# A change to a kernel

A Trainium2 kernel in raw Bass. Each change is traced through the code before it is run; then its result is given, and at the end why.

## The inputs

From the reference program:

~~~python
D_MODEL = 1024
BATCH = 1
SEQ = 512
DEPTH = 2
HEAD_DIM = 64
BLOCK = 128
A_HEADS = 8
A_KV = 2
WINDOW = 128
B_HEADS = 8
B_KV = 2
GRID_W = 64
C_WIDTH = 512
C_GROUPS = 4
C_GROUP_DIM = C_WIDTH // C_GROUPS
CHUNK = 128
N_BRANCH = 3
BRANCH_WIDTH = 512
ROPE_THETA = 10000.0
MEM_LEN = 256
X_HEADS = 4
X_HEAD_DIM = 128
X_WIDTH = X_HEADS * X_HEAD_DIM
D_FF = 2816
CONV_W = 3
ALPHA = (2 * DEPTH) ** 0.25
BETA = (8 * DEPTH) ** -0.25
LN_EPS = 1e-5
RMS_EPS = 1e-6
A_Q_W = A_HEADS * HEAD_DIM
A_KV_W = A_KV * HEAD_DIM
B_Q_W = B_HEADS * HEAD_DIM
B_KV_W = B_KV * HEAD_DIM
IN_SIZES = (A_Q_W, A_KV_W, A_KV_W, B_Q_W, B_KV_W, B_KV_W, 2 * C_WIDTH, N_BRANCH * D_MODEL)
D_IN = sum(IN_SIZES)
EPS = 1e-6
D_FF_2 = 4 * D_MODEL
N_EVEN = (DEPTH + 1) // 2
N_ODD = DEPTH // 2
BLOCK_Q = 128
REL_BUCKETS = 32
REL_MAX_DIST = 128
N_BIAS_HEADS = 8
SSD_D_INNER = D_MODEL
SSD_HEAD_DIM = 64
SSD_HEADS = SSD_D_INNER // SSD_HEAD_DIM
SSD_GROUPS = 4
SSD_STATE = 128
SSD_CONV = 4
RET_HEADS = 4
def setup_inputs(seed=0):
    out = dict(first_inputs(seed))
    for name, value in second_inputs(seed + 1).items():
        if name != "x":
            out[name + "_2"] = value
    return out
def setup_inputs(seed=0):
    import zlib
    import numpy as np
    out = dict(_drawn_inputs(seed))
    spreads = {}
    factors = {'b_gate': 4.392,
     'a_sink': 24.671,
     'b_q_gain': 8.0,
     'b_k_gain': 8.0,
     'c_ln_g': 8.0,
     'c_ln_b': 8.0,
     'c_bs': 8.0,
     'f_conv_b': 4.881,
     'e_conv_b_2': 5.837,
     'e_D_2': 16.477,
     'o_sinks_2': 8.0}
    for name, (base, spread) in spreads.items():
        noise = np.random.default_rng([zlib.crc32(name.encode()), seed]).standard_normal(out[name].shape)
        drawn = base * np.exp(spread * noise) if base else spread * noise
        out[name] = jnp.asarray(drawn.astype(out[name].dtype))
    for name, factor in factors.items():
        out[name] = (out[name] * factor).astype(out[name].dtype)
    return out
~~~

## The kernel

This version passes the check below. Parts that the changes do not touch are left out, as marked.

~~~python
from contextlib import ExitStack
import math
import numpy as np
import concourse.bass as bass
from concourse import mybir
ALU = mybir.AluOpType
ACT = mybir.ActivationFunctionType
AX = mybir.AxisListType.X
F32 = mybir.dt.float32
F32R = mybir.dt.float32r
ds = bass.ds
P = 128
S = 512
D = 1024
KD = D // P
NB = S // P
# ... lines 17 to 24 left out
NEG = -1.0e30
# ... lines 26 to 29 left out
TT = 24
# ... lines 31 to 84 left out
def build(nc, a, out, bias_dram):
    ctx = ExitStack()
    with ctx:
        def sb(name, shape, dt=F32):
            return ctx.enter_context(nc.sbuf_tensor(name, shape, dt))
        W32 = sb("w_raw", [P, WRING, WMAX * P])
        WH = sb("w_high", [P, HRING, HWIDE], F32R)
        WL = sb("w_low", [P, HRING, HWIDE], F32R)
        X = sb("x_t", [P, KD, S])
        XH = sb("x_high", [P, KD, S], F32R)
        XL = sb("x_low", [P, KD, S], F32R)
        with nc.sbuf_tensor("rounded_tiles", [P, TT, S], F32R) as TR:
# ... lines 97 to 106 stand in the diff
        RF = sb("plain_tiles", [P, RT, S])
        mask = sb("mask", [P, 3 * P])
        diag = sb("diag", [P, P])
        zero = sb("zero", [P, 1])
        prm = sb("params", [P, 112])
        PB = sb("second_params", [P, 267])
        st = sb("stats", [P, 64])
        scale_rows = sb("scales", [P, P])
        MD = sb("modulations", [P, 96])
        G = ctx.enter_context(nc.psum_tensor("gemm", [P, 2, S], F32))
        Q = ctx.enter_context(nc.psum_tensor("scores", [P, 4, S], F32))
        O = ctx.enter_context(nc.psum_tensor("outs", [P, 2, S], F32))
# ... lines 119 to 122 left out
        sem = {n: ctx.enter_context(nc.semaphore(n)) for n in names}
# ... lines 124 to 126 left out
        class Engine:
            def __init__(self, kind, eng, waits):
# ... lines 129 to 139 left out
                self.seen = Seen([(n, 16 if "landed" in n or n == "out_stored" else 1) for n in waits])
            def tick(self, name, by=1):
                self.ticks[name] += by
                return self.ticks[name]
# ... lines 144 to 172 left out
        def unit(me, w, K, src, bank, cols=P, N=S, ready=None, begin=True, end=True, between=None):
            s, landed = fetch(me, w, K * cols, cols)
# ... lines 175 to 185 left out
                            me.pe.wait_ge(sem["dve_step"], ready[k])
# ... lines 187 to 225 left out
                        me.pe.wait_ge(sem["dve_step"], ready[k])
# ... lines 227 to 236 left out
        def long_unit(me, w, K, src, bank, ready=None, between=None):
            first = WMAX
            unit(me, w[:, 0:first, :], first, src, bank, ready=ready, end=False, between=between)
            return unit(me, w[:, first:K, :], K - first, lambda k: src(first + k), bank,
                        ready=ready and ready[first:], begin=False)
# ... lines 242 to 244 left out
                me.dve.sem_inc(sem["bank_free"], 1)
# ... lines 246 to 263 left out
        def mm(me, o, l, r, start=True, stop=True):
            return me.eng.matmul(o, l, r, start=start, stop=stop)
# ... lines 266 to 271 left out
                me.sp.wait_ge(sem["dve_step"], max(made, free))
# ... lines 273 to 281 left out
        def bc(ap, n):
            return ap.unsqueeze(1).broadcast_to([ap.shape[0], n, ap.shape[1]])
# ... lines 284 to 308 left out
        def softmax(me, maps, nk, scale, bias, pm, sink=None, nmap=4):
# ... lines 310 to 350 left out
        def turn(me, pm, pt, nkb, nmap=4):
# ... lines 352 to 389 left out
                    me.dve.wait_ge(sem["dve_step"], free)
                    me.dve.wait_ge(sem["act_step"], me.c_ready)
                    if i:
                        me.dve.wait_ge(sem["dve_step"], me.mod_turned)
                    me.dve.tensor_scalar(acc, W32[:, s_, :], c_act[:, 0:1], None, ALU.mult).then_inc(sem["dve_step"], 1)
                else:
                    me.dve.wait_ge(sem["dve_step"], me.mod_last)
                    me.dve.scalar_tensor_tensor(acc, W32[:, s_, :], c_act[:, k:k + 1], acc, ALU.mult,
                                                ALU.add).then_inc(sem["dve_step"], 1)
# ... lines 399 to 403 left out
                    me.dve.wait_ge(sem["dve_step"], read)
                    me.dve.transpose(turned, acc).then_inc(sem["dve_step"], 1)
                    if i >= KD:
                        me.dve.wait_ge(sem["pe_step"], me.mod_summed)
                    me.dve.wait_ge(sem["dve_step"], me.mod_turned)
                    me.dve.reduce_sum(T2[:, 6, 0:32], turned.rearrange("p (t j) -> p t j", j=32),
                                      AX).then_inc(sem["dve_step"], 1)
# ... lines 411 to 415 left out
                me.pe.wait_ge(sem["dve_step"], me.mod_folded)
                for q in range(4):
                    last = mm(me, Q[32 * q:32 * q + 32, 0, 0:8], M["fold"][:, 0:32], T2[:, 6, q:32:4])
                last.then_inc(sem["pe_step"], 1)
            if me.dve:
                me.dve.wait_ge(sem["pe_step"], me.mod_summed)
                me.dve.tensor_copy(MD[:, n:n + 8], Q[:, 0, 0:8]).then_inc(sem["dve_step"], 1)
# ... lines 423 to 429 left out
                me.dve.wait_ge(sem["dve_step"], start - 1)
                me.dve.sem_inc(sem["dve_step"], 1)
            if me.act:
                me.act.wait_ge(sem["dve_step"], start)
# ... lines 434 to 466 left out
                        me.act.wait_ge(sem["dve_step"], mul[q - 2])
                    me.act.wait_ge(sem["unit_done"], done)
                    me.act.activation(acc, o, ACT.Identity, bias=c["f_conv_b"][:, tile:tile + 1],
                                      scale=kc[1]).then_inc(sem["act_step"], 1)
                left, right = me.tick("dve_step"), me.tick("dve_step")
                if me.dve:
                    me.dve.wait_ge(sem["act_step"], first)
                    me.dve.scalar_tensor_tensor(acc[:, 1:S], o[:, 0:S - 1], kc[0], acc[:, 1:S], ALU.mult,
                                                ALU.add).then_inc(sem["dve_step"], 1)
                    me.dve.wait_ge(sem["dve_step"], left)
                    me.dve.scalar_tensor_tensor(acc[:, 0:S - 1], o[:, 1:S], kc[2], acc[:, 0:S - 1], ALU.mult,
                                                ALU.add).then_inc(sem["dve_step"], 1)
# ... lines 479 to 485 left out
                    me.act.wait_ge(sem["dve_step"], ready[0])
                    me.act.activation(ga, ga, ACT.Gelu).then_inc(sem["act_step"], 1)
                mul[q] = me.tick("dve_step")
                if me.dve:
                    me.dve.wait_ge(sem["act_step"], gelu)
                    me.dve.wait_ge(sem["dve_step"], ready[1])
                    me.dve.tensor_tensor(h, ga, gb, ALU.mult).then_inc(sem["dve_step"], 1)
# ... lines 493 to 496 left out
                    me.act.wait_ge(sem["dve_step"], mul[q])
                    me.act.activation(hi, h, ACT.Copy).then_inc(sem["act_step"], 1)
                low[q] = me.tick("dve_step")
                if me.dve:
                    me.dve.wait_ge(sem["act_step"], high[q])
                    me.dve.tensor_tensor(lo, h, hi.bitcast(F32), ALU.subtract).then_inc(sem["dve_step"], 1)
# ... lines 503 to 527 left out
                        me.dve.wait_ge(sem["act_step"], me.x_done)
                        me.dve.scalar_tensor_tensor(X[:, j, :], X[:, j, :], scale, G[:, j % 2, :], ALU.mult,
                                                    ALU.add).then_inc(sem["dve_step"], 1)
# ... lines 531 to 548 left out
                me.dve.wait_ge(sem["pe_step"], me.part_mean)
                me.dve.wait_ge(sem["dve_step"], after)
                me.dve.tensor_tensor(X[:, j, :], X[:, j, :], O[:, 0, :], ALU.subtract).then_inc(sem["dve_step"], 1)
            me.square_made[j] = me.tick("act_step")
            if me.act:
                me.act.wait_ge(sem["dve_step"], moved)
                me.act.activation(norm_square(j), X[:, j, :], ACT.Square).then_inc(sem["act_step"], 1)
# ... lines 556 to 563 left out
                        me.dve.wait_ge(sem["dve_step"], added)
                        me.dve.tensor_tensor(total if j == first - 1 else O[:, 0, :],
                                             X[:, 0, :] if j == 1 else O[:, 0, :],
                                             X[:, j, :], ALU.add).then_inc(sem["dve_step"], 1)
# ... lines 568 to 570 left out
                        me.dve.wait_ge(sem["dve_step"], summed)
                        me.dve.tensor_scalar(total, total, KD / first, None, ALU.mult).then_inc(sem["dve_step"], 1)
# ... lines 573 to 577 left out
                    me.dve.wait_ge(sem["dve_step"], moved)
                    me.dve.tensor_tensor(total, X[:, first, :] if j == first + 1 else total,
                                         X[:, j, :], ALU.add).then_inc(sem["dve_step"], 1)
# ... lines 581 to 583 left out
                me.pe.wait_ge(sem["dve_step"], me.part_total)
# ... lines 585 to 595 left out
                    me.dve.wait_ge(sem["act_step"], me.square_made[j])
                    if j > 1:
                        me.dve.wait_ge(sem["dve_step"], me.squares_total - 1)
                    me.dve.tensor_tensor(total, total, norm_square(j), ALU.add).then_inc(sem["dve_step"], 1)
        def square_sums(me, first, last, added=None):
# ... lines 601 to 603 left out
                        me.pe.wait_ge(sem["dve_step"], added)
# ... lines 605 to 607 left out
                    me.pe.wait_ge(sem["act_step"], me.square_made[j])
# ... lines 609 to 614 left out
                    done.then_inc(sem["pe_step"], 1)
# ... lines 616 to 621 left out
                    me.act.wait_ge(sem["pe_step"], me.squares_read[j - 4])
                me.act.activation(sq, tile, ACT.Square).then_inc(sem["act_step"], 1)
# ... lines 624 to 629 left out
                    me.pe.wait_ge(sem["act_step"], me.squares_made[i])
# ... lines 631 to 633 left out
                    last.then_inc(sem["pe_step"], 1)
# ... lines 635 to 643 left out
                me.act.wait_ge(sem["dve_step"], added)
                if j >= 4:
                    me.act.wait_ge(sem["dve_step"], me.branch_total[j - 3])
                me.act.activation(sq, Y[:, j, :], ACT.Square).then_inc(sem["act_step"], 1)
# ... lines 648 to 650 left out
                    me.dve.wait_ge(sem["act_step"], made)
                    if j > 1:
                        me.dve.wait_ge(sem["dve_step"], me.branch_total[j - 1])
# ... lines 654 to 827 left out
            def keys(first, last):
                for j in range(first, last):
                    memory_unit(me, l, j, j % 2)
# ... lines 831 to 1185 left out
        def mixer(me, l):
# ... lines 1187 to 1327 left out
            for j in range(4):
# ... lines 1329 to 1332 left out
                if me.act:
                    me.act.wait_ge(sem["dve_step"], scaled)
                    me.act.activation(V[:, j, :], V[:, j, :], ACT.Identity, bias=c["c_ln_b"][:, j:j + 1],
                                      scale=c["c_ln_g"][:, j:j + 1]).then_inc(sem["act_step"], 1)
# ... lines 1337 to 1362 left out
            for g in range(4):
                turned = me.tick("pe_step")
# ... lines 1365 to 1393 left out
            def c_gated(g):
                gated = me.tick("dve_step")
# ... lines 1396 to 1415 left out
            scored, turned, kept, valued, split, biased_at, made_exp, diag_made = {}, {}, {}, {}, {}, {}, {}, {}
            b_ready = {}
            def place(s):
                i = s % 16
                blk, pr = i // 4, i % 4
                lo_, hi_ = (max(blk - 1, 0), min(blk + 2, NB)) if s < 16 else (0, NB)
                return blk, pr, pr // 2, lo_, hi_ - lo_
            def scores(s):
                blk, pr, g, kb, nkb = place(s)
                qt, kd = (Aq, Ak) if s < 16 else (Bq, Bk)
                scored[s] = me.tick("pe_step")
                if me.pe:
# ... lines 1428 to 1434 left out
                    if s == 16:
                        me.pe.wait_ge(sem["dve_step"], max(b_ready["q"], b_ready["scale"]))
                        me.pe.wait_ge(sem["keys_landed"], b_ready["k"])
                    for m in range(2):
                        last = mm(me, Q[:, 2 * (s % 2) + m, 0:nkb * P],
                                  qt[64 * m:64 * m + 64, pr, blk * P:(blk + 1) * P],
                                  kd[64 * m:64 * m + 64, g, kb * P:(kb + nkb) * P])
                    last.then_inc(sem["pe_step"], 1)
            def peak(s):
                blk, pr, g, kb, nkb = place(s)
# ... lines 1445 to 1462 stand in the diff
                        me.dve.tensor_reduce(nm, logits, AX, ALU.max, negate=True).then_inc(sem["dve_step"], 1)
                        me.dve.wait_ge(sem["dve_step"], steps[0])
                        me.dve.tensor_tensor(nm, nm, rq[:, blk, 2 * pr:2 * pr + 2], ALU.mult).then_inc(sem["dve_step"], 1)
                made_exp[s] = [me.tick("act_step") for _ in range(3 if s < 16 else 2)]
                if me.act:
                    me.act.wait_ge(sem["dve_step"], steps[-1])
# ... lines 1469 to 1475 stand in the diff
                                              accum_out=sm[:, m:m + 1]).then_inc(sem["act_step"], 1)
                    if s < 16:
                        me.act.activation(sk, sk, ACT.Exp).then_inc(sem["act_step"], 1)
            def inverse(s):
                at = 8 * (s % 2)
                sm, sk = st[:, at + 2:at + 4], st[:, at + 4:at + 6]
                summed = me.tick("dve_step") if s < 16 else None
                rec = me.tick("dve_step")
                if me.dve:
                    me.dve.wait_ge(sem["act_step"], made_exp[s][-1])
                    if s < 16:
                        me.dve.tensor_tensor(sm, sm, sk, ALU.add).then_inc(sem["dve_step"], 1)
                        me.dve.wait_ge(sem["dve_step"], summed)
                    me.dve.reciprocal(sm, sm).then_inc(sem["dve_step"], 1)
                    me.dve.wait_ge(sem["dve_step"], rec)
                diag_made[s] = [me.tick("dve_step") for _ in range(2)]
                if me.dve:
                    for m in range(2):
                        p_ = T2[:, 2 * (s % 2) + m, 0:place(s)[4] * P]
                        me.dve.tensor_scalar(p_, p_, sm[:, m:m + 1], None, ALU.mult).then_inc(sem["dve_step"], 1)
            def turn_over(s):
                blk, pr, g, kb, nkb = place(s)
# ... lines 1498 to 1512 left out
            def values(s):
                blk, pr, g, kb, nkb = place(s)
# ... lines 1515 to 1782 left out
        def mlp(me, layer, tables=None):
# ... lines 1784 to 1816 left out
            def down(first, last):
                split_at = [low[q] for q in range(first, last)]
                for j in range(KD):
                    make = unit if last - first <= KD else long_unit
                    done = make(me, w2[first * P:last * P, j * P:(j + 1) * P].rearrange("(k p) n -> p k n", p=P),
                                last - first, lambda k: ring(first + k), j % 2,
                                ready=split_at if j == 0 else None)
# ... lines 1824 to 1846 left out
        def even(me):
# ... lines 1848 to 1870 left out
            def conv_first(j, done, bank):
                first = me.tick("act_step")
                if me.act:
                    me.act.wait_ge(sem["unit_done"], done)
                    me.act.activation(T[:, j, :], G[:, bank, :], ACT.Identity, bias=cb_[:, j:j + 1],
                                      scale=cw[:, 48 + j:49 + j]).then_inc(sem["act_step"], 1)
# ... lines 1877 to 1907 left out
            def cross_products(g, free):
                cb_read[g], crossed[g] = me.tick("pe_step"), me.tick("dve_step")
                if me.pe:
                    me.pe.wait_ge(sem["act_step"], max(convolved[8 + g], convolved[12 + g]))
                    if free is not None:
                        me.pe.wait_ge(sem["dve_step"], free[0])
                        me.pe.wait_ge(sem["act_step"], free[1])
# ... lines 1915 to 1922 left out
            def plain_in(dst, done, bank, free=None, scale=1.0):
                made = me.tick("act_step")
                if me.act:
                    if free is not None:
                        me.act.wait_ge(sem[free[0]], free[1])
                    me.act.wait_ge(sem["unit_done"], done)
# ... lines 1929 to 1938 stand in the diff
            selected = me.tick("dve_step")
            if me.dve:
                me.dve.wait_ge(sem["bias_stored"], me.bias_out)
                for hh in range(2):
# ... lines 1943 to 1949 left out
            biased, negative, exped, logged, soft_made, dA = (me.tick("dve_step"), me.tick("dve_step"),
# ... lines 1951 to 1957 left out
            if me.act:
                me.act.wait_ge(sem["dve_step"], negative)
                me.act.activation(soft, soft, ACT.Exp).then_inc(sem["act_step"], 1)
                me.act.wait_ge(sem["act_step"], exped)
                me.act.activation(soft, soft, ACT.Ln, bias=M["ones"][0:16, 0:1]).then_inc(sem["act_step"], 1)
# ... lines 1963 to 1973 left out
            flipped, natural = me.tick("pe_step"), me.tick("dve_step")
# ... lines 1975 to 2015 left out
            kt = lambda h: T[:, (17, 19)[h % 2], :]
            vraw = T[:, 23, :]
            vn = lambda h: T[:, 21 + h % 2, :].rearrange("p (c f) -> p c f", c=NB)
            bias = lambda h: T2[:, 7 - h % 2, :]
            spread_in, exps, mults, read, y_made, gated, stat = {}, {}, {}, {}, {}, {}, {}
            landed = {}
# ... lines 2022 to 2059 left out
            def decays(p, hh):
                E, tmp = ebuf[p % 2][:, 1280 * hh:1280 * hh + 1280], ebuf[p % 2][:, 2560 + 512 * hh:3072 + 512 * hh]
                exps[p, hh] = me.tick("act_step", 10)
                if me.act:
# ... lines 2064 to 2066 left out
                    for cs in range(NB):
                        for cl in range(cs, NB):
# ... lines 2069 to 2071 left out
                            me.act.activation(E[:, at:at + P], src[:, cl * P:(cl + 1) * P], ACT.Exp,
                                              bias=seg[cl - cs][:, h:h + 1]).then_inc(sem["act_step"], 1)
# ... lines 2074 to 2099 left out
            def squared(p):
                made = me.tick("act_step")
                if me.act:
                    me.act.wait_ge(sem["dve_step"], gated[p])
# ... lines 2104 to 2123 left out
            def hankel_in(h, free):
                landed["bias", h] = me.tick("hankel", 16)
                r = bias_dram[0, h:h + 1]
                if me.act:
# ... lines 2128 to 2148 stand in the diff
                if kind == "z":
                    return next_unit(n * P)
                return next_unit(Q0 + "qkv".index(kind) * D + n * P)
            for p in range(8):
# ... lines 2153 to 2160 left out
                for n, (kind, j) in enumerate(UNITS[p]):
# ... lines 2162 to 2178 left out
                    if kind in "qkv":
                        landed[kind, j] = plain_in({"q": qt, "k": kt, "v": lambda h: vraw}[kind](j), done, bank,
                                                   ("act_step", exps[7, 1]) if kind == "v" else ("dve_step", mults[5, 1]),
                                                   0.125 if kind == "q" else 1.0)
                for tile in pending:
                    conv_silu(*tile)
                if made is not None:
# ... lines 2186 to 2195 stand in the diff
            pt = lambda s: T2[:, 4 + s % 2, :]
            spare = lambda s: 2 * ((s - 1) % 2) + 1
            spare_free = {}
            scored, peaked, exped, mixed, turned, kept, valued, pend, added = ({} for _ in range(9))
            hd, sq, tmp = T[:, 20, :], T[:, 0, :], T[:, 1, :]
            heads_high = lambda h: R[:, 16 + h, :] if h < 4 else TR[:, 4 + 2 * (h - 4), :] if h < 6 else R[:, h - 4, :]
            heads_low = lambda h: R[:, 20 + h, :] if h < 4 else TR[:, 5 + 2 * (h - 4), :] if h < 6 else R[:, h, :]
            turned_v, ready, norms = {}, {}, {}
            def scores(s):
                h, blk, nk = place(s)
                scored[s] = me.tick("pe_step")
# ... lines 2207 to 2241 stand in the diff
                sm, r1 = st[:, at + 2:at + 4], st[:, at + 4:at + 5]
                rec, second, scaled, mixed[s] = (me.tick("dve_step") for _ in range(4))
                if me.dve:
                    me.dve.wait_ge(sem["act_step"], exped[s])
                    me.dve.reciprocal(sm, sm).then_inc(sem["dve_step"], 1)
                    me.dve.wait_ge(sem["dve_step"], rec)
                    me.dve.tensor_tensor(r1, sm[:, 1:2], lam, ALU.mult).then_inc(sem["dve_step"], 1)
                    me.dve.tensor_scalar(pm(s)[:, 0, 0:nk], pm(s)[:, 0, 0:nk], sm[:, 0:1], None,
                                         ALU.mult).then_inc(sem["dve_step"], 1)
                    me.dve.wait_ge(sem["dve_step"], scaled)
                    me.dve.scalar_tensor_tensor(pm(s)[:, 0, 0:nk], pm(s)[:, 1, 0:nk], r1, pm(s)[:, 0, 0:nk], ALU.mult,
                                                ALU.add).then_inc(sem["dve_step"], 1)
            def turn_over(s):
                h, blk, nk = place(s)
# ... lines 2256 to 2262 left out
                if me.act:
                    me.act.wait_ge(sem["pe_step"], turned[s])
                    if s >= 2:
                        me.act.wait_ge(sem["pe_step"], valued[s - 2])
                    me.act.activation(pt(s)[:, 0:nk], maps(s)[:, 0, 0:nk], ACT.Copy).then_inc(sem["act_step"], 1)
            def values(s):
                h, blk, nk = place(s)
                valued[s] = me.tick("pe_step")
                if me.pe:
                    me.pe.wait_ge(sem["act_step"], max(kept[s], turned_v[h], norms.get(("kept", h - 2), 0)))
                    if h == 1 and blk == 0:
                        me.pe.wait_ge(sem["dve_step"], ready["ssd"][-1])
                    for b in range(blk + 1):
                        last = mm(me, O[:, h % 2, blk * P:(blk + 1) * P], vn(h)[:, b, :], pt(s)[:, b * P:(b + 1) * P],
                                  b == 0, b == blk)
                    last.then_inc(sem["pe_step"], 1)
            def turn_v(h, s):
                bank = spare(s)
                flipped, turned_v[h] = me.tick("pe_step"), me.tick("act_step")
                if me.pe:
                    me.pe.wait_ge(sem["act_step"], max(landed["v", h], exped.get(s - 1, 0)))
                    for b in range(NB):
                        last = me.pe.transpose(Q[:, bank, b * P:(b + 1) * P], vraw[:, b * P:(b + 1) * P], M["ident"])
                    last.then_inc(sem["pe_step"], 1)
                landed["vfree"] = flipped
                if me.act:
                    me.act.wait_ge(sem["pe_step"], flipped)
                    me.act.activation(vn(h).rearrange("p c f -> p (c f)"), Q[:, bank, :],
                                      ACT.Copy).then_inc(sem["act_step"], 1)
                spare_free[s] = ("act_step", turned_v[h])
            def head_out(h):
                norms["kept", h], norms["sq", h] = me.tick("act_step"), me.tick("act_step")
                if me.act:
# ... lines 2296 to 2298 left out
                    me.act.activation(hd, O[:, h % 2, :], ACT.Copy).then_inc(sem["act_step"], 1)
# ... lines 2300 to 2350 left out
            def out_unit(j, row, K, src, wait):
                bank = count[0] % 2
                count[0] += 1
                return unit(me, wo[row:row + K * P, j * P:(j + 1) * P].rearrange("(k p) n -> p k n", p=P), K, src, bank,
                            ready=wait), bank
# ... lines 2356 to 2367 left out
            def issue(s):
                h, blk, nk = place(s)
# ... lines 2370 to 2385 left out
            def empty(s):
                for kind, n, done, bank in pend[s]:
# ... lines 2388 to 2391 left out
                    else:
                        landed[kind, n] = plain_in({"q": qt, "k": kt}[kind](n), done, bank,
                                                           scale=0.125 if kind == "q" else 1.0)
            def ssd_scale(part):
# ... lines 2396 to 2417 left out
                if part in (2, 3, 4):
                    for p in range(*((0, 2), (2, 5), (5, 8))[part - 2]):
# ... lines 2420 to 2424 left out
                        if me.act:
                            me.act.wait_ge(sem["dve_step"], scaled)
                            me.act.activation(R[:, p, :], T[:, p, :], ACT.Copy).then_inc(sem["act_step"], 1)
                        if me.dve:
                            me.dve.wait_ge(sem["act_step"], high)
                            me.dve.tensor_tensor(R[:, 8 + p, :], T[:, p, :], R[:, p, :].bitcast(F32),
                                                 ALU.subtract).then_inc(sem["dve_step"], 1)
                        ready["ssd"].append(low)
            for s in range(33):
                h, blk, _ = place(s)
# ... lines 2435 to 2442 left out
                if s < 32:
                    if blk == 0:
                        turn_v(h, s)
                        if s >= 4 and h < 7:
# ... lines 2447 to 2460 stand in the diff
                    if s < 5:
                        ssd_scale(s)
                if s >= 1:
                    values(s - 1)
# ... lines 2465 to 2479 left out
        def odd_tables(me):
            me.hankels = me.tick("hankel", 16 * 8)
            me.angles = me.tick("tables", 32)
            if me.sp:
                me.sp.wait_ge(sem["dve_step"], me.x_ready[-1])
                for h in range(8):
                    r = bias_dram[1, h:h + 1]
                    me.sp.dma_start(T[:, 20 + h // 2, 256 * (h % 2):256 * (h % 2) + 256],
                                    bass.AP(r.tensor, r.offset + 256, [[1, P], [1, 256]])).then_inc(sem["hankel"], 16)
                for i in range(2):
                    me.sp.dma_start(T[:, 6 + i, :], a["ropes"][:, 4 + i, :]).then_inc(sem["tables"], 16)
        def odd(me):
            w, wo = a["o_w_in_2"][0], a["o_w_out_2"][0]
            cols = lambda c0: w[:, c0:c0 + P].rearrange("(k p) n -> p k n", p=P)
            sinks, nsink = PB[:, 259:267], st[:, 48:56]
            flat = lambda t: t.rearrange("p t n -> p (t n)")
            cos, sin, turn_tmp = T[:, 6, :], T[:, 7, :], T[:, 19, :]
# ... lines 2497 to 2503 stand in the diff
            homes = ((T, (8, 9, 10, 11, 12, 13)), (RF, (16, 17, 18, 19, None, None)), (RF, (4, 5, 6, 7, None, None)),
                     (T, (0, 1, 2, 3, 16, 17)))
            def home(h, n):
# ... lines 2507 to 2515 left out
            def kept_as(dst, done, bank, func=ACT.Copy, scale=1.0, after=None):
                made = me.tick("act_step")
                if me.act:
# ... lines 2519 to 2521 left out
                    me.act.activation(dst, G[:, bank, :], func, scale=scale).then_inc(sem["act_step"], 1)
# ... lines 2523 to 2525 left out
            if me.dve:
                me.dve.tensor_scalar(nsink, sinks, -1.0, None, ALU.mult).then_inc(sem["dve_step"], 1)
            first_two = unit_pair(me, odd_pair(), KD, xs, me.x_ready)
            raw = [kept_as(T[:, 4 + i, :], first_two[i], i) for i in range(2)]
            q_made = [kept_as(qs(pr), *next_unit(3 * D + pr * P), scale=0.125) for pr in range(2)]
# ... lines 2531 to 2534 left out
                for b in range(NB):
                    last = me.pe.transpose(Q[:, 1, b * P:(b + 1) * P], T[:, 5, b * P:(b + 1) * P], M["ident"])
                last.then_inc(sem["pe_step"], 1)
# ... lines 2538 to 2554 stand in the diff
                blk, pr = s // 4, s % 4
                kb = max(blk - 1, 0)
                return blk, pr, pr // 2, kb, blk + 1 - kb
            def scores(s):
                blk, pr, g, kb, nkb = place(s)
                nk = nkb * P
                scored[s] = me.tick("pe_step")
# ... lines 2562 to 2599 stand in the diff
                sm, sk = st[:, at + 2:at + 4], st[:, at + 4:at + 6]
                summed, rec = me.tick("dve_step"), me.tick("dve_step")
                scaled[s] = me.tick("dve_step", 2)
                if me.dve:
                    me.dve.wait_ge(sem["act_step"], exped[s])
                    me.dve.tensor_tensor(sm, sm, sk, ALU.add).then_inc(sem["dve_step"], 1)
                    me.dve.wait_ge(sem["dve_step"], summed)
                    me.dve.reciprocal(sm, sm).then_inc(sem["dve_step"], 1)
                    me.dve.wait_ge(sem["dve_step"], rec)
                    for m in range(2):
                        me.dve.tensor_scalar(pm(s)[:, m, 0:nk], pm(s)[:, m, 0:nk], sm[:, m:m + 1], None,
                                             ALU.mult).then_inc(sem["dve_step"], 1)
            def turn_over(s):
                nkb = place(s)[4]
# ... lines 2614 to 2621 left out
                if me.act:
                    me.act.wait_ge(sem["pe_step"], turned[s])
                    if s >= 2:
                        me.act.wait_ge(sem["pe_step"], valued[s - 2])
                    me.act.activation(pt(s)[:, :, 0:nkb * P], Q[:, 2 * (s % 2):2 * (s % 2) + 2, 0:nkb * P],
                                      ACT.Copy).then_inc(sem["act_step"], 1)
            def values(s):
                blk, pr, g, kb, nkb = place(s)
# ... lines 2630 to 2648 left out
            landed, made = {}, {}
# ... lines 2650 to 2671 left out
            def turn_in(h, n):
                if n >= 4:
                    return
                bank, free = side["bank"], side["free"]
# ... lines 2676 to 3028 left out
~~~

## The check

Each version is built for the chip and then run in the instruction-level simulator with its race detector on. The run must end, and the outputs must be finite and agree with the reference within bounds. A version can fail by a data race, a semaphore race, a deadlock, NaN or inf, wrong values, a read of memory that it has not written, or a refusal by the build. The simulator fills memory that was never written with NaN and refuses most reads of bytes that still belong to an earlier tile.

## Change 1, to the kernel above

~~~diff
--- before.py
+++ after.py
@@ -97,10 +97,7 @@
             pass
         T = sb("tiles", [P, TT, S])
         MAT = sb("mats", [P, len(CONSTS), P])
-        FLIP = sb("flip_high", [P, P], F32R)
         M = {n: MAT[:, i, :] for i, n in enumerate(CONSTS)}
-        with nc.sbuf_tensor("rounded_work", [P, 8, S], F32R) as T2R:
-            pass
         T2 = sb("work", [P, 8, S])
         with nc.sbuf_tensor("split_tiles", [P, RT, S], F32R) as R:
             pass
@@ -1445,18 +1442,16 @@
                 nk, at = nkb * P, 8 * (s % 2)
                 nm, sm, sk = st[:, at:at + 2], st[:, at + 2:at + 4], st[:, at + 4:at + 6]
                 logits, probs = Q[:, 2 * (s % 2):2 * (s % 2) + 2, 0:nk], T2[:, 2 * (s % 2):2 * (s % 2) + 2, 0:nk]
-                steps = [me.tick("dve_step") for _ in range(4 if s < 16 else 2)]
+                steps = [me.tick("dve_step") for _ in range(3 if s < 16 else 2)]
                 if me.dve:
                     me.dve.wait_ge(sem["pe_step"], scored[s])
                     if s < 16:
-                        me.dve.scalar_tensor_tensor(probs, logits, 0.125,
-                                                    bc(mask[:, (kb - blk + 1) * P:(kb - blk + 1) * P + nk], 2),
-                                                    ALU.mult, ALU.add).then_inc(sem["dve_step"], 1)
-                        me.dve.wait_ge(sem["dve_step"], steps[0])
-                        me.dve.tensor_reduce(nm, probs, AX, ALU.max, negate=True).then_inc(sem["dve_step"], 1)
+                        for m in range(2):
+                            me.dve.tensor_tensor_reduce(probs[:, m, :], logits[:, m, :],
+                                                        mask[:, (kb - blk + 1) * P:(kb - blk + 1) * P + nk], -0.125,
+                                                        nsink[:, 2 * pr + m:2 * pr + m + 1], ALU.add, ALU.min,
+                                                        nm[:, m:m + 1]).then_inc(sem["dve_step"], 1)
                         me.dve.wait_ge(sem["dve_step"], steps[1])
-                        me.dve.tensor_tensor(nm, nm, nsink[:, 2 * pr:2 * pr + 2], ALU.min).then_inc(sem["dve_step"], 1)
-                        me.dve.wait_ge(sem["dve_step"], steps[2])
                         me.dve.tensor_tensor(sk, nm, c["sink"][:, 2 * pr:2 * pr + 2],
                                              ALU.add).then_inc(sem["dve_step"], 1)
                     else:
@@ -1469,7 +1464,7 @@
                     for m in range(2):
                         if s < 16:
                             me.act.activation(probs[:, m, :], probs[:, m, :], ACT.Exp, bias=nm[:, m:m + 1],
-                                              accum_out=sm[:, m:m + 1]).then_inc(sem["act_step"], 1)
+                                              scale=-1.0, accum_out=sm[:, m:m + 1]).then_inc(sem["act_step"], 1)
                         else:
                             me.act.activation(probs[:, m, :], logits[:, m, :], ACT.Exp, bias=nm[:, m:m + 1],
                                               scale=rq[:, blk, 2 * pr + m:2 * pr + m + 1],
@@ -1929,10 +1924,8 @@
                     me.act.activation(dst, G[:, bank, :], ACT.Copy, scale=scale).then_inc(sem["act_step"], 1)
                 me.bank_freed[bank] = ("act_step", made)
                 return made
-            me.flip_made = me.tick("act_step")
             if me.act:
                 me.act.wait_ge(sem["dve_step"], me.tables_made)
-                me.act.activation(FLIP[:], M["flip"], ACT.Copy).then_inc(sem["act_step"], 1)
             first_two = unit_pair(me, even_pair(), KD, xs, me.x_ready)
             firsts = [conv_first(8 + 4 * i, first_two[i], i) for i in range(2)]
             count[0] = 1
@@ -2128,21 +2121,19 @@
                     if free is not None:
                         me.act.wait_ge(sem["pe_step"], free)
                     me.act.dma_start(bias(h), bass.AP(r.tensor, r.offset, [[1, P], [1, S]])).then_inc(sem["hankel"], 16)
-            bias_high = lambda h: TR[:, 10 - h if h < 2 else 2 + h % 2, :]
-            bias_low = lambda h: T2R[:, 7 - h % 2, :]
+            turned_bias = lambda h: T[:, 10 - h if h < 2 else 2 + h % 2, :]
             bias_made = {}
-            def bias_split(h, free):
-                high, bias_made[h] = me.tick("act_step"), me.tick("dve_step")
-                if me.act:
-                    me.act.wait_ge(sem["hankel"], landed["bias", h])
-                    me.act.wait_ge(sem["dve_step"], free[0])
-                    if free[1] is not None:
-                        me.act.wait_ge(sem["pe_step"], free[1])
-                    me.act.activation(bias_high(h), bias(h), ACT.Copy).then_inc(sem["act_step"], 1)
-                if me.dve:
-                    me.dve.wait_ge(sem["act_step"], high)
-                    me.dve.tensor_tensor(bias_low(h), bias(h), bias_high(h).bitcast(F32),
-                                         ALU.subtract).then_inc(sem["dve_step"], 1)
+            def bias_turn(h, bank, bank_free, tile_free):
+                flipped, bias_made[h] = me.tick("pe_step"), me.tick("act_step")
+                if me.pe:
+                    me.pe.wait_ge(sem["hankel"], landed["bias", h])
+                    me.pe.wait_ge(sem["act_step"], bank_free)
+                    mm(me, Q[:, bank, :], M["flip"], bias(h)).then_inc(sem["pe_step"], 1)
+                if me.act:
+                    me.act.wait_ge(sem["pe_step"], flipped)
+                    me.act.wait_ge(sem["dve_step"], tile_free)
+                    me.act.activation(turned_bias(h), Q[:, bank, :], ACT.Copy).then_inc(sem["act_step"], 1)
+                return "act_step", bias_made[h]
             def unit_of(kind, n):
                 if kind == "c":
                     return next_unit(D + n * P)
@@ -2186,10 +2177,9 @@
                     added_up(p - 1, made)
                 if p == 4:
                     hankel_in(0, None)
-                if p == 6:
-                    bias_split(0, (gated[4], None))
             outputs(7)
             last_square = squared(7)
+            first_bias = bias_turn(0, 3, exps[7, 1], gated[4])
             place = lambda s: (s // NB, s % NB, (s % NB + 1) * P)
             maps = lambda s: Q[:, 2 * (s % 2):2 * (s % 2) + 2, :]
             pm = lambda s: T2[:, 2 * (s % 2):2 * (s % 2) + 2, :]
@@ -2207,35 +2197,33 @@
                 if me.pe:
                     me.pe.wait_ge(sem["act_step"], max(landed["q", h], landed["k", h], kept.get(s - 2, 0)))
                     if s >= 2:
-                        me.pe.wait_ge(sem["act_step"], exped[s - 2])
+                        me.pe.wait_ge(sem["dve_step"], peaked[s - 2])
+                    if s == 1:
+                        me.pe.wait_ge(sem["act_step"], first_bias[1])
                     if s - 1 in spare_free:
                         me.pe.wait_ge(sem[spare_free[s - 1][0]], spare_free[s - 1][1])
-                    if blk == 0:
-                        me.pe.wait_ge(sem["act_step"], me.flip_made)
-                        me.pe.wait_ge(sem["dve_step"], bias_made[h])
-                    for m in range(2):
-                        mm(me, maps(s)[:, m, 0:nk], FLIP[:], bias_high(h)[:, S - nk:S], True, False)
-                        mm(me, maps(s)[:, m, 0:nk], FLIP[:], bias_low(h)[:, S - nk:S], False, False)
                     for m in range(2):
                         last = mm(me, maps(s)[:, m, 0:nk], qt(h)[64 * m:64 * m + 64, blk * P:(blk + 1) * P],
-                                  kt(h)[64 * m:64 * m + 64, 0:nk], False, True)
+                                  kt(h)[64 * m:64 * m + 64, 0:nk])
                     last.then_inc(sem["pe_step"], 1)
             def peak(s):
                 h, blk, nk = place(s)
                 at = 8 * (s % 2)
                 nm, sm = st[:, at:at + 2], st[:, at + 2:at + 4]
-                peaked[s] = me.tick("dve_step")
+                peaked[s] = me.tick("dve_step", 2)
                 if me.dve:
                     me.dve.wait_ge(sem["pe_step"], scored[s])
-                    me.dve.tensor_reduce(nm, maps(s)[:, :, 0:nk], AX, ALU.max, negate=True).then_inc(sem["dve_step"], 1)
+                    me.dve.wait_ge(sem["act_step"], bias_made[h])
+                    for m in range(2):
+                        me.dve.tensor_tensor_reduce(pm(s)[:, m, 0:nk], maps(s)[:, m, 0:nk], turned_bias(h)[:, S - nk:S],
+                                                    -1.0, -NEG, ALU.add, ALU.min,
+                                                    nm[:, m:m + 1]).then_inc(sem["dve_step"], 1)
                 exped[s] = me.tick("act_step", 2)
                 if me.act:
                     me.act.wait_ge(sem["dve_step"], peaked[s])
-                    if s >= 2:
-                        me.act.wait_ge(sem["pe_step"], turned[s - 2])
                     for m in range(2):
-                        me.act.activation(pm(s)[:, m, 0:nk], maps(s)[:, m, 0:nk], ACT.Exp, bias=nm[:, m:m + 1],
-                                          accum_out=sm[:, m:m + 1]).then_inc(sem["act_step"], 1)
+                        me.act.activation(pm(s)[:, m, 0:nk], pm(s)[:, m, 0:nk], ACT.Exp, bias=nm[:, m:m + 1],
+                                          scale=-1.0, accum_out=sm[:, m:m + 1]).then_inc(sem["act_step"], 1)
             def inverse(s):
                 h, blk, nk = place(s)
                 at = 8 * (s % 2)
@@ -2447,14 +2435,15 @@
                             hankel_in(h + 1, scored[s - 1])
                     if blk == 0 and h == 0:
                         hankel_in(1, None)
+                    if blk == 1 and h < 7:
+                        spare_free[s] = bias_turn(h + 1, spare(s), exped[s - 1],
+                                                  max(ready["ssd"][-1], peaked[s - 2]) if h else gated[7])
                     if blk == 1 and h >= 1:
                         head_out(h - 1)
                     if blk == 2 and h >= 1:
                         spare_free[s] = head_stat(h - 1, spare(s), exped[s - 1])
                     if blk == 3 and h >= 1:
                         spare_free[s] = head_scale(h - 1, spare(s), exped[s - 1])
-                    if blk == 2 and h < 7:
-                        bias_split(h + 1, (ready["ssd"][-1] if h else gated[7], scored[s - 3] if h else None))
                     issue(s)
                     peak(s)
                     inverse(s)
@@ -2497,7 +2486,7 @@
             qs = lambda pr: T[:, pr, :]
             keys = lambda g: T[:, 16 + g, :]
             vs = T[:, 18, :].rearrange("p (c f) -> p c f", c=NB)
-            bias = lambda i, h: R[:, 12 * i + h // 2, 256 * (h % 2):256 * (h % 2) + 256]
+            bias = lambda h: T[:, 20 + h // 2, 256 * (h % 2):256 * (h % 2) + 256]
             pm = lambda s: T2[:, s % 2, :].rearrange("p (m n) -> p m n", m=2)
             pt = lambda s: T2[:, 2 + s % 2, :].rearrange("p (m n) -> p m n", m=2)
             decay = lambda h: T2[:, 4 + h, :]
@@ -2538,17 +2527,18 @@
             if me.act:
                 me.act.wait_ge(sem["pe_step"], natural)
                 me.act.activation(T[:, 18, :], Q[:, 1, :], ACT.Copy).then_inc(sem["act_step"], 1)
-            split_bias = []
+            flipped, bias_made = {}, {}
             for i in range(4):
-                high = me.tick("act_step")
-                split_bias.append(me.tick("dve_step"))
-                if me.act:
-                    me.act.wait_ge(sem["hankel"], me.hankels)
-                    me.act.activation(R[:, i, :], T[:, 20 + i, :], ACT.Copy).then_inc(sem["act_step"], 1)
-                if me.dve:
-                    me.dve.wait_ge(sem["act_step"], high)
-                    me.dve.tensor_tensor(R[:, 12 + i, :], T[:, 20 + i, :], R[:, i, :].bitcast(F32),
-                                         ALU.subtract).then_inc(sem["dve_step"], 1)
+                bank = (0, 2, 3, 0)[i]
+                flipped[i], bias_made[i] = me.tick("pe_step"), me.tick("act_step")
+                if me.pe:
+                    me.pe.wait_ge(sem["hankel"], me.hankels)
+                    if i == 3:
+                        me.pe.wait_ge(sem["act_step"], bias_made[0])
+                    mm(me, Q[:, bank, :], M["flip"], T[:, 20 + i, :]).then_inc(sem["pe_step"], 1)
+                if me.act:
+                    me.act.wait_ge(sem["pe_step"], flipped[i])
+                    me.act.activation(T[:, 20 + i, :], Q[:, bank, :], ACT.Copy).then_inc(sem["act_step"], 1)
             scored, peaked, exped, scaled, turned, kept, valued, split, pend = ({} for _ in range(9))
             UNITS = [("s", 2), ("s", 3)] + [(0, n) for n in range(6)] + [(1, n) for n in range(6)] + [(2, 0), (2, 1)]
             def place(s):
@@ -2562,38 +2552,38 @@
                 if me.pe:
                     me.pe.wait_ge(sem["act_step"], max(q_made[pr], v_made, kept.get(s - 2, 0)))
                     me.pe.wait_ge(sem["keys_landed"], doubled)
-                    me.pe.wait_ge(sem["dve_step"], split_bias[pr])
-                    for m in range(2):
-                        for i in range(2):
-                            mm(me, Q[:, 2 * (s % 2) + m, 0:nk], FLIP[:], bias(i, 2 * pr + m)[:, 256 - nk:256],
-                               i == 0, False)
+                    if s < 2:
+                        me.pe.wait_ge(sem["act_step"], bias_made[3])
+                    else:
+                        me.pe.wait_ge(sem["dve_step"], peaked[s - 2])
                     for m in range(2):
                         last = mm(me, Q[:, 2 * (s % 2) + m, 0:nk],
                                   qs(pr)[64 * m:64 * m + 64, blk * P:(blk + 1) * P],
-                                  keys(g)[64 * m:64 * m + 64, kb * P:(kb + nkb) * P], False, True)
+                                  keys(g)[64 * m:64 * m + 64, kb * P:(kb + nkb) * P])
                     last.then_inc(sem["pe_step"], 1)
             def peak(s):
                 blk, pr, g, kb, nkb = place(s)
                 nk, at = nkb * P, 8 * (s % 2)
                 nm, sm, sk = st[:, at:at + 2], st[:, at + 2:at + 4], st[:, at + 4:at + 6]
                 logits = Q[:, 2 * (s % 2):2 * (s % 2) + 2, 0:nk]
-                highest, bounded, peaked[s] = me.tick("dve_step"), me.tick("dve_step"), me.tick("dve_step")
+                bounded, peaked[s] = me.tick("dve_step", 2), me.tick("dve_step")
                 if me.dve:
                     me.dve.wait_ge(sem["pe_step"], scored[s])
+                    me.dve.wait_ge(sem["act_step"], bias_made[pr])
                     me.dve.wait_ge(sem["dve_step"], negated)
-                    me.dve.tensor_reduce(nm, logits, AX, ALU.max, negate=True).then_inc(sem["dve_step"], 1)
-                    me.dve.wait_ge(sem["dve_step"], highest)
-                    me.dve.tensor_tensor(nm, nm, nsink[:, 2 * pr:2 * pr + 2], ALU.min).then_inc(sem["dve_step"], 1)
+                    for m in range(2):
+                        me.dve.tensor_tensor_reduce(pm(s)[:, m, 0:nk], logits[:, m, :],
+                                                    bias(2 * pr + m)[:, 256 - nk:256], -1.0,
+                                                    nsink[:, 2 * pr + m:2 * pr + m + 1], ALU.add, ALU.min,
+                                                    nm[:, m:m + 1]).then_inc(sem["dve_step"], 1)
                     me.dve.wait_ge(sem["dve_step"], bounded)
                     me.dve.tensor_tensor(sk, nm, sinks[:, 2 * pr:2 * pr + 2], ALU.add).then_inc(sem["dve_step"], 1)
                 exped[s] = me.tick("act_step", 3)
                 if me.act:
                     me.act.wait_ge(sem["dve_step"], peaked[s])
-                    if s >= 2:
-                        me.act.wait_ge(sem["pe_step"], turned[s - 2])
                     for m in range(2):
-                        me.act.activation(pm(s)[:, m, 0:nk], logits[:, m, :], ACT.Exp, bias=nm[:, m:m + 1],
-                                          accum_out=sm[:, m:m + 1]).then_inc(sem["act_step"], 1)
+                        me.act.activation(pm(s)[:, m, 0:nk], pm(s)[:, m, 0:nk], ACT.Exp, bias=nm[:, m:m + 1],
+                                          scale=-1.0, accum_out=sm[:, m:m + 1]).then_inc(sem["act_step"], 1)
                     me.act.activation(sk, sk, ACT.Exp).then_inc(sem["act_step"], 1)
             def inverse(s):
                 nk, at = place(s)[4] * P, 8 * (s % 2)
~~~

### Trace

1. The diff, hunk by hunk.
 - Allocation: `FLIP` and the `T2R` alias of `T2` are dropped.
 - Mixer `peak`: scale, mask, max and sink fuse into two `tensor_tensor_reduce`, ticks fall from 4 to 3, and Exp gets `scale=-1.0`.
 - Even, start: the `FLIP` copy and `me.flip_made` go.
 - Even, bias: `bias_split` becomes `bias_turn`, a PE flip into a Q bank and an ACT copy to T tiles.
 - After the p loop: `first_bias = bias_turn(0, 3, exps[7, 1], gated[4])`.
 - Even `scores`/`peak`: the bias leaves the PE accumulation and is added on VectorE, which writes `pm(s)`.
 - Even loop: `bias_turn(h + 1, spare(s), ...)` at blk 1.
 - Odd: `bias` moves from R to T 20..23, flipped through banks 0, 2, 3, 0, and `peak` is fused likewise.

2. Allocation and names. The printed uses of `FLIP`, `me.flip_made`, `bias_high`, `bias_low` and `split_bias` are all removed with their definitions. `turned_bias(h)` lies in T: 10 for h=0, 9 for h=1, then 2 and 3 alternating, the same tile indices as the former TR view. Space only shrinks.

3. Mixer arithmetic. Old: 0.125·l + mask, then exp(p + nm). New: p = -0.125(l + mask), nm = min(sink seed, min p), then exp(-p + nm). With a mask of 0 or about -1e30, -0.125 times it is about +1.25e29, finite, and its exponent goes to 0. Values agree. Ticks: steps[0], steps[1] for m=0, 1, then `sk` on steps[2], and ACT waits `steps[-1]`: three increments for three ticks. The seed `nsink` is read one instruction earlier than before, without the former steps[0] wait; its writer is in left-out lines, so that stays open but is a small matter. Operands: one PSUM tensor and one SBUF tensor plus a [P,1] scalar, which respects the one-PSUM-input rule for VectorE.

4. Even arithmetic. p = -(l + b), nm = min(1e30, p), exp(-p + nm) = exp(l + b - max). `M["flip"]` is fp32, as is `bias(h)`, so no high/low split is needed. N is 512 fp32, one bank. `peaked[s]` ticks by 2 with two increments.

5. Does VectorE now overwrite `pm(s)` while PE still transposes `pm(s-2)`? The ACT wait on `turned[s - 2]` is gone. At s=2, VectorE waits `scored[2]`; PE's scores(2) waits `kept[0]`, and ACT produced `kept[0]` only after `turned[0]`. The chain reaches VectorE through `scored[2]`; closed. Q reuse: scores(2) needs the reader of banks 0, 1 done, which is now VectorE; `peaked[s - 2]` covers it, and `kept` covers the turned copy. Correct.

6. The hankel semaphore. PE now waits `landed["bias", h]`. Can a later DMA fill the count? `hankel_in(1, None)` is issued by ACT at s=0. ACT has earlier in its queue the copy of `first_bias`, which waits `flipped`, raised after PE's wait for load 0. Load 1 therefore starts after load 0 was awaited. At s=4, `hankel_in(2, scored[3])`: PE waited for load 1 at s=1, before scored[3]. At h=6, s=24, load 7 waits `scored[23]`, after PE's wait for load 6 at s=21. Clean.

7. Tile reuse of `turned_bias`. At s=13 (h=3) the target is head 4 in T[2], last read for head 2 by peak(11). `peaked[s - 2]` is peaked[11]. At s=5, head 2 overwrites T[2] after `ready["ssd"][-1]`; ssd_scale has run for s=0..4 by then. The ACT wait closes this one.

8. The spare banks in the loop. spare(s) = 2·((s-1)%2)+1: spare(1)=1, spare(5)=1, spare(4)=3. At s=1 the flip for head 1 writes bank 1, whose scores(0) contents were read by peak(0); `exped[0]` implies `peaked[0]`. `spare_free[1]` then holds scores(2) back. Good for every blk 1 trip.

9. The flip outside the loop, `bias_turn(0, 3, exps[7, 1], gated[4])`. PE writes bank 3 and increments `flipped`; ACT waits it and reads `Q[:, bank, :]` of bank 3, raising act_step to `first_bias[1]`. Which PE instruction next writes bank 3? The change assumes scores(1), banks 2 and 3: `if s == 1: me.pe.wait_ge(sem["act_step"], first_bias[1])`. But spare(0) = 2·((-1)%2)+1 = 3, and iteration 0 has `if blk == 0: turn_v(h, s)`, which is turn_v(0, 0): `me.pe.transpose(Q[:, bank, b * P:(b + 1) * P], ...)` into bank 3.

10. Does anything hold turn_v(0, 0) until ACT has finished reading? Its wait is act_step at least `max(landed["v", h], exped.get(s - 1, 0))`. `exped.get(-1, 0)` is 0. `landed["v", 0]` must exist before `issue(0)`, so it comes from `plain_in` in the p loop, traced before `first_bias`; its tick is smaller than `first_bias[1]`. Reaching it does not imply the bias copy.

11. Other PE waits in between. scores(0) is printed whole: act_step of `landed["q", 0]`, `landed["k", 0]`, `kept.get(-2, 0)`, all from the p loop or 0; no s>=2 wait, no s==1 wait, and -1 is not in `spare_free`. Scores(1) cannot come first, because turn_v(0, 0) would then destroy bank 3 of its logits. Lines 2435 to 2442 are left out; a PE wait on a later act_step could hide there, yet nothing printed supplies it. The later ACT read in turn_v raises `spare_free[0]` and guards scores(1), so the added s==1 wait protects a use that was already protected and misses this one.

12. Schedule of the overlap. PE: flip matmul, small matmuls of scores(0) into bank 0 and 1, four transposes into bank 3. ACT: after `flipped`, a 512-column copy from bank 3 that also waits `gated[4]`. The two engines touch the same bytes and bank with no edge between the ACT read and the PE write. The Trainium skill's PSUM page states that a TensorE write and a ScalarE access on one bank and quadrant at once collide, without arbitration. On a bad interleaving, turned_bias(0) would also get transposed values.

13. Odd, briefly. Flips use banks 0, 2, 3 and 0 again; i=3 waits `bias_made[0]`; the copy to T[20+i] follows the flip that read it. Scores(0) and (1) wait `bias_made[3]`, the last of the ACT copies, which on the in-order ACT queue also follows the read of bank 1 for T[18]. `bounded` ticks 2, `peaked` 1: three increments. `negated` is awaited before `nsink`. No fault found.

14. Weighing. The clear finding is the unguarded reuse of Q bank 3: ACT reading the first flipped bias against PE's turn_v(0, 0). It depends on no data, only on the missing edge, so a race detector should report it. Remaining doubt is the eight left-out loop lines and the seed order of step 3. The forecast is a data race.

Verdict before the run: it fails with a data race (chance of passing: 14 in 100).

### Result

The version failed with a data race.

~~~text
PsumBankConflict: PSUM bank conflict (core 0): Activation READ(scores) and the earlier PE WRITE(scores) both use PSUM bank 5, partitions 0-31, and nothing orders them: the earlier instruction is PE instruction #9505 and engine Activation is only synchronized with PE instructions through #9499.
Prior Instruction I-27243 :  PE Matmult out=[dt.float32@scores_set+1920:[[2048, 128], [1, 128]]] in=[dt.float32@mats_set:[[1408, 128], [1, 128]], dt.float32@tiles_set+12160:[[12288, 128], [1, 128]]] start_tensor_calc=True stop_tensor_calc=True is_transpose=True tile_size=(128, 128) tile_position=(0, 0)  update:S[pe_step]++1
Current Instruction I-8655 : ACT Activation wait:S[dve_step]>=1713 out=[dt.float32@tiles_set+5120:[[12288, 128], [1, 512]]] in=[dt.float32@scores_set+1536:[[2048, 128], [1, 512]], 0, 1, 0] func=ActivationFunctionType.Copy  update:S[act_step]++1
~~~

## Trying a fix

Steps 9 to 11 found it. Activation I-8655 reads scores+1536, `Q` bank 3 (PSUM bank 5), into `T[10]`; PE I-27243, #9505, is `turn_v(0, 0)`'s fourth transpose, at +1920. #9499 is likely the flip. Its ACT wait must include `first_bias[1]`; the `s == 1` wait is too late.

~~~diff
--- before.py
+++ after.py
@@ -2269,5 +2269,5 @@
                 flipped, turned_v[h] = me.tick("pe_step"), me.tick("act_step")
                 if me.pe:
-                    me.pe.wait_ge(sem["act_step"], max(landed["v", h], exped.get(s - 1, 0)))
+                    me.pe.wait_ge(sem["act_step"], max(landed["v", h], exped.get(s - 1, first_bias[1])))
                     for b in range(NB):
                         last = me.pe.transpose(Q[:, bank, b * P:(b + 1) * P], vraw[:, b * P:(b + 1) * P], M["ident"])
~~~

At s = 0 the default now makes PE wait until the first bias copy has read bank 3; later heads find `exped[s - 1]` and are unchanged. No tick or space is added. The copy needs only the earlier flip and `gated[4]`, so no wait cycle arises. What remains is a hidden second fault, mainly in the odd part: first writes to banks 0, 2 and 3, or a left-out use of T 20 to 23. A pass is likely. Chance of passing: 80 in 100.

The patched version passed the check.

The run confirms that this one wait was missing and shows no second fault, in the simulator; the patched version was not run on a chip. The patch cures the fault, giving up the overlap of the first copy with `turn_v(0, 0)` and the PE work behind it. "must include `first_bias[1]`" is too strong: any PE wait for it between the flip and the first transpose would do. The `s == 1` wait stays redundant, as it was before the patch by step 11.

## Why change 1 failed

The rule that decides the case is that PE and ACT accesses to one PSUM bank in the same 32 partitions need an order; it is in the message and on the Trainium skill's PSUM page. Before the change the bias reached the scores through PE matmuls, so no ACT copy of a flipped bias read a `Q` bank ahead of the transposes.

A run on a chip would be harmed if the two met: the skill page says a collision ends in error 1004 and mostly gives readers wrong data. If PE came first, the bias would already be overwritten.

The trace in hindsight. One count in step 3 was wrong: the read of `nsink` moved from the third instruction to the first, so it comes two instructions earlier and has lost both the steps[0] and the steps[1] wait before it; the verdict does not rest on this. Steps 9 to 12 decided it and hold. Step 10 rested on the unseen `UNITS` for where `landed["v", 0]` is made, and step 11 on loop lines left out; the message settles what they had to show, since nothing ordered the copy and the transpose. The seed doubt of step 3 is settled for the simulator only: the patched version keeps that read of `nsink` and passed.

To carry over. When a change adds a producer and reader in a PSUM bank ahead of a software-pipelined loop, evaluate the loop's bank formula at its first index, and check that the first writer of that bank is ordered after the new reader, by its own wait or through a chain of others, defaults such as `.get(s - 1, 0)` included.
